# A change to a kernel

A Trainium2 kernel in Tile for eight cores. Each change is traced through the code before it is run; then its result is given, and at the end why.

## The reference

~~~python
import math
import jax, jax.numpy as jnp
from jax import lax
import numpy as np
D_MODEL = 1024
BATCH = 1
SEQ = 512
DEPTH = 1
N_META = 16
ATTN_HEADS = 4
ATTN_HEAD_DIM = 64
ATTN_VALUE_DIM = 2 * ATTN_HEAD_DIM
ATTN_WIDTH = ATTN_HEADS * ATTN_VALUE_DIM
CONV_WIDTH = D_MODEL - ATTN_WIDTH
CONV_K = 3
MIX_WIDTH = ATTN_WIDTH + CONV_WIDTH
IN_PROJ_WIDTH = 3 * ATTN_WIDTH + 3 * CONV_WIDTH
N_EXPERTS = 16
EC_CAPACITY_FACTOR = 2
D_FF_EXPERT = 2 * D_MODEL
ROPE_THETA = 10000.0
Q_BLOCK = 128
NORM_EPS = 1e-6
kernel_name = "hymba_diffattn_shortconv_ec_moe"
def rms_norm(x, g):
    xf = x.astype(jnp.float32)
    y = xf * lax.rsqrt(jnp.mean(xf * xf, axis=-1, keepdims=True) + NORM_EPS)
    return (y * g.astype(jnp.float32)).astype(x.dtype)
def rope_tables(n):
    d = ATTN_HEAD_DIM
    inv_freq = ROPE_THETA ** (-jnp.arange(0, d, 2, dtype=jnp.float32) / d)
    ang = jnp.arange(n, dtype=jnp.float32)[:, None] * inv_freq[None, :]
    ang = jnp.concatenate([ang, ang], axis=-1)
    return jnp.cos(ang), jnp.sin(ang)
def apply_rope(x, cos, sin):
    half = x.shape[-1] // 2
    x1, x2 = x[..., :half], x[..., half:]
    rot = jnp.concatenate([-x2, x1], axis=-1)
    return (x * cos + rot * sin).astype(x.dtype)
def diff_attention_group(q, k, v, lq1, lk1, lq2, lk2, subln_g, lam_init, cos, sin):
    B, L, _ = q.shape
    Lp = cos.shape[0]
    H, d = ATTN_HEADS, ATTN_HEAD_DIM
    pad = Lp - L
    q = jnp.pad(q.reshape(B, L, H, 2, d), ((0, 0), (0, pad), (0, 0), (0, 0), (0, 0)))
    k = jnp.pad(k.reshape(B, L, H, 2, d), ((0, 0), (0, pad), (0, 0), (0, 0), (0, 0)))
    v = jnp.pad(v.reshape(B, L, H, 2 * d), ((0, 0), (0, pad), (0, 0), (0, 0)))
    q = apply_rope(q.transpose(0, 2, 3, 1, 4), cos, sin)
    k = apply_rope(k.transpose(0, 2, 3, 1, 4), cos, sin)
    v32 = v.transpose(0, 2, 1, 3).astype(jnp.float32)
    lam = (jnp.exp(jnp.sum(lq1.astype(jnp.float32) * lk1.astype(jnp.float32)))
           - jnp.exp(jnp.sum(lq2.astype(jnp.float32) * lk2.astype(jnp.float32)))
           + lam_init)
    key_valid = jnp.arange(Lp) < L
    scale = d ** -0.5
    n_blk = Lp // Q_BLOCK
    qb = jnp.moveaxis(q.reshape(B, H, 2, n_blk, Q_BLOCK, d), 3, 0)
    def one_block(qi):
        s = jnp.einsum('bhiqd,bhikd->bhiqk', qi, k,
                       preferred_element_type=jnp.float32) * scale
        s = jnp.where(key_valid, s, jnp.finfo(jnp.float32).min)
        p = jax.nn.softmax(s, axis=-1)
        a = p[:, :, 0] - lam * p[:, :, 1]
        return jnp.einsum('bhqk,bhkv->bhqv', a, v32)
    o = lax.map(one_block, qb)
    o = o.transpose(1, 0, 3, 2, 4).reshape(B, Lp, H, 2 * d)[:, :L]
    o = rms_norm(o, subln_g) * (1.0 - lam_init)
    return o.reshape(B, L, ATTN_WIDTH).astype(q.dtype)
def centred_depthwise_conv(u, w):
    L = u.shape[1]
    half = CONV_K // 2
    up = jnp.pad(u, ((0, 0), (half, half), (0, 0)))
    return sum(w[j] * up[:, j:j + L] for j in range(CONV_K))
def expert_choice_ffn(h, w_router, w_gate, w_up, w_down):
    B, L, D = h.shape
    cap = EC_CAPACITY_FACTOR * L // N_EXPERTS
    def one_group(hs):
        logits = jnp.einsum('ld,de->le', hs, w_router, preferred_element_type=jnp.float32)
        aff = jax.nn.softmax(logits, axis=-1)
        g, idx = lax.top_k(aff.T, cap)
        xg = hs[idx]
        a = jnp.einsum('ecd,edf->ecf', xg, w_gate)
        u = jnp.einsum('ecd,edf->ecf', xg, w_up)
        y = jnp.einsum('ecf,efd->ecd', jax.nn.silu(a) * u, w_down)
        y = y * g[..., None].astype(y.dtype)
        out = jnp.zeros((L, D), y.dtype).at[idx.reshape(-1)].add(y.reshape(-1, D))
        return out.astype(hs.dtype)
    return lax.map(one_group, h)
def setup_float32(seed: int = 0) -> dict:
    key = jax.random.key(0)
    ks = jax.random.split(key, 20)
    f32 = jnp.float32
    nrm = lambda k, shape, s: jax.random.normal(k, shape, f32) * s
    gain = lambda k, shape: 1.0 + 0.02 * jax.random.normal(k, shape, f32)
    return {
        "x": nrm(ks[0], (BATCH, SEQ, D_MODEL), 1.0),
        "meta_tokens": nrm(ks[1], (N_META, D_MODEL), 1.0),
        "mix_norm_g": gain(ks[2], (DEPTH, D_MODEL)),
        "w_in": nrm(ks[3], (DEPTH, D_MODEL, IN_PROJ_WIDTH), D_MODEL ** -0.5),
        "conv_w": nrm(ks[4], (DEPTH, CONV_K, CONV_WIDTH), CONV_K ** -0.5),
        "lambda_q1": nrm(ks[5], (DEPTH, ATTN_HEAD_DIM), 0.1),
        "lambda_k1": nrm(ks[6], (DEPTH, ATTN_HEAD_DIM), 0.1),
        "lambda_q2": nrm(ks[7], (DEPTH, ATTN_HEAD_DIM), 0.1),
        "lambda_k2": nrm(ks[8], (DEPTH, ATTN_HEAD_DIM), 0.1),
        "attn_subln_g": gain(ks[9], (DEPTH, ATTN_VALUE_DIM)),
        "w_out": nrm(ks[10], (DEPTH, MIX_WIDTH, D_MODEL), MIX_WIDTH ** -0.5),
        "ffn_norm_g": gain(ks[11], (DEPTH, D_MODEL)),
        "w_router": nrm(ks[12], (DEPTH, D_MODEL, N_EXPERTS), D_MODEL ** -0.5),
        "w_gate": nrm(ks[13], (DEPTH, N_EXPERTS, D_MODEL, D_FF_EXPERT), D_MODEL ** -0.5),
        "w_up": nrm(ks[14], (DEPTH, N_EXPERTS, D_MODEL, D_FF_EXPERT), D_MODEL ** -0.5),
        "w_down": nrm(ks[15], (DEPTH, N_EXPERTS, D_FF_EXPERT, D_MODEL), D_FF_EXPERT ** -0.5),
        "final_norm_g": gain(ks[16], (D_MODEL,)),
    }
def reference_float32(x, meta_tokens, mix_norm_g, w_in, conv_w, lambda_q1, lambda_k1, lambda_q2,
              lambda_k2, attn_subln_g, w_out, ffn_norm_g, w_router, w_gate, w_up, w_down,
              final_norm_g):
    B = x.shape[0]
    meta = jnp.broadcast_to(meta_tokens.astype(x.dtype)[None], (B, N_META, D_MODEL))
    h = jnp.concatenate([meta, x], axis=1)
    L = h.shape[1]
    Lp = -(-L // Q_BLOCK) * Q_BLOCK
    cos, sin = rope_tables(Lp)
    splits = [ATTN_WIDTH, 2 * ATTN_WIDTH, 3 * ATTN_WIDTH,
              3 * ATTN_WIDTH + CONV_WIDTH, 3 * ATTN_WIDTH + 2 * CONV_WIDTH]
    for l in range(DEPTH):
        lam_init = 0.8 - 0.6 * math.exp(-0.3 * l)
        hn = rms_norm(h, mix_norm_g[l])
        proj = jnp.einsum('bld,dp->blp', hn, w_in[l])
        q, k, v, cx, cb, cc = jnp.split(proj, splits, axis=-1)
        attn = diff_attention_group(q, k, v, lambda_q1[l], lambda_k1[l], lambda_q2[l],
                                    lambda_k2[l], attn_subln_g[l], lam_init, cos, sin)
        conv = cb * centred_depthwise_conv(cc * cx, conv_w[l])
        mixed = jnp.concatenate([attn, conv.astype(attn.dtype)], axis=-1)
        h = h + jnp.einsum('blm,md->bld', mixed, w_out[l])
        h = h + expert_choice_ffn(rms_norm(h, ffn_norm_g[l]), w_router[l], w_gate[l],
                                  w_up[l], w_down[l])
    y = rms_norm(h, final_norm_g)
    return y[:, N_META:, :]
_drawn_inputs = setup_float32
def setup_float32(seed=0):
    import zlib
    import numpy as np
    out = dict(_drawn_inputs(seed))
    spreads = {}
    factors = {'lambda_q1': 8.0,
     'lambda_k2': 2.9,
     'attn_subln_g': 5.13,
     'ffn_norm_g': 4.893,
     'final_norm_g': 2.848}
    for name, (base, spread) in spreads.items():
        noise = np.random.default_rng([zlib.crc32(name.encode()), seed]).standard_normal(out[name].shape)
        drawn = base * np.exp(spread * noise) if base else spread * noise
        out[name] = __import__('jax').numpy.asarray(drawn.astype(out[name].dtype))
    for name, factor in factors.items():
        out[name] = (out[name] * factor).astype(out[name].dtype)
    return out
def setup_inputs():
    return {k: jnp.asarray(v).astype(jnp.bfloat16) for k, v in setup_float32(0).items()}
def reference(**inputs):
    out = reference_float32(**{k: v.astype(jnp.float32) for k, v in inputs.items()})
    return jax.tree.map(lambda v: v.astype(jnp.bfloat16), out)
~~~

## The kernel

This version passes the check below. Parts that the changes do not touch are left out, as marked.

~~~python
import contextlib
import ml_dtypes
import numpy as np
import concourse.bass as bass
from concourse import mybir
from concourse.libnrt import PhysicalAddress, get_dma_mask_from_physical, logical_to_physical_core_id
BF = mybir.dt.bfloat16
F16 = mybir.dt.float16
F32 = mybir.dt.float32
ALU = mybir.AluOpType
ACT = mybir.ActivationFunctionType
AX = mybir.AxisListType
GROUPS = [list(range(8))]
L = 528
CAP = 66
OWN = 64
OT = 80
D = 1024
KT = 8
TILES = [(16, 128), (144, 128), (272, 128), (400, 128), (0, 16)]
HALVES = [(0, 272), (272, 256)]
TINY = 1.5e-38
RING = 14
def input_shard_spec():
    ax = ("core_a", "core_b", "hbm")
    return {
        "w_gate": (None, ax, None, None),
        "w_up": (None, ax, None, None),
        "w_down": (None, ax, None, None),
    }
def _tables():
    j = np.arange(32, dtype=np.float32)
    inv = np.float32(10000.0) ** (-(2.0 * j) / np.float32(64.0))
    ang = np.arange(L, dtype=np.float32)[None, :] * inv.astype(np.float32)[:, None]
    cos = np.cos(ang).astype(np.float32)
    sin = np.sin(ang).astype(np.float32)
    esel = np.zeros((8, 32, 2, 128), dtype=np.float32)
    for c in range(8):
        for q in range(2):
            for z in range(2):
                esel[c, 16 * z + 2 * c + q, q, :] = 1.0
    return np.stack([cos, sin], axis=1), esel
def kernel(tc, ins, outs):
    nc = tc.nc
    V, S, G, T, SP = nc.vector, nc.scalar, nc.gpsimd, nc.tensor, nc.sync
# ... lines 46 to 53 left out
    def sync_dep(a, b):
        tc.add_manual_dep(
            a.ins, b.ins.name,
            mybir.DependencyInfo(mybir.DependencyClass.Sync, mybir.DependencyReason.DATA),
            reason="pace",
        )
    with contextlib.ExitStack() as es:
# ... lines 61 to 69 left out
        def big(name, dt=F32, shape=(128, 2, 512)):
            return ps2.tile(list(shape), dt, name=name, tag="big")
        def acc(name, dt=F32, shape=(128, 2, 512)):
            return psa.tile(list(shape), dt, name=name, tag="acc")
        def small(name, shape, dt=F32):
            return ps1.tile(list(shape), dt, name=name, tag="small")
        class Slab:
            def __init__(self, pool, nbytes, name, tag):
                self.ap = pool.tile([128, nbytes // 4], F32, name=name, tag=tag)[:]
                self.pos = 0
            def take(self, shape, dt=F32):
                size = 4 if dt == F32 else 2
                n = int(np.prod(shape[1:])) * size
                w = self.ap[0:shape[0], self.pos // 4:(self.pos + n + 3) // 4]
                self.pos += (n + 3) // 4 * 4
                assert self.pos <= self.ap.shape[1] * 4, (self.pos, self.ap.shape)
                w = w if dt == F32 else w.bitcast(dt)
                w = w[:, 0:n // size]
                if len(shape) == 2:
                    return w
                lab = "abcd"[:len(shape) - 1]
                kw = {ch: v for ch, v in zip(lab, shape[1:])}
                return w.rearrange("p (" + " ".join(lab) + ") -> p " + " ".join(lab), **kw)
        def rtile(name, shape, dt=F32):
            return Slab(rq, 2112, name, "rq").take(shape, dt)
        def fslab(name):
            return Slab(ring, 8192, name, "ring")
# ... lines 97 to 102 left out
        ET = mybir.EngineType
        ms.enter_context(tc.manual_schedule(engines={ET.PE, ET.Activation, ET.DVE, ET.Pool, ET.SP}))
        xown = sp.tile([128, KT, OT], BF, name="xown")
        xt = T3.take([128, 5, D], BF)
# ... lines 107 to 111 left out
        ident = cp.tile([128, 128], BF, name="ident")
        gmix = cp.tile([8, 128], BF, name="gmix")
        grow = cp.tile([32, 128], BF, name="grow")
        lamv = cp.tile([1, 4, 64], BF, name="lamv")
        eselT = cp.tile([32, 2, 128], F16, name="eselT")
        gfr = cp.tile([1, D], BF, name="gfr")
        onesr = cp.tile([1, OWN], BF, name="onesr")
        epsT = cp.tile([128, 512], BF, name="epsT")
        iotaT = cp.tile([128, CAP], BF, name="iotaT")
        warm = cp.tile([1, 8], F32, name="warm")
        ss = sp.tile([128, 5], F32, name="ss")
        dm = cp.tile([128, 512], BF, name="dm")
# ... lines 124 to 129 left out
        S.dma_start(out=gmix[:], in_=ins["mix_norm_g"].rearrange("o (k p) -> (o k) p", p=128))
        S.dma_start(out=xt[0:16, 4, :], in_=meta[:, :])
        S.activation(warm[:], warm[:], ACT.Exp)
        for i in range(4):
            SP.dma_start(out=xt[:, i, :], in_=x[128 * i:128 * i + 128, :])
        SP.dma_start(out=csT[0:32], in_=cs_d[:, :, :])
        wo_a = T3.take([128, 4, D], BF)
        wo_c = T2.take([128, 8, D], BF)
        wo = ins["w_out"][0]
        pid = nc.sync.partition_id()
        gid = nc.gpsimd.partition_id()
        def wcol(dst, off, n, mul):
            SP.dma_start(out=dst, in_=w_in[:, bass.ds(mul + off, n)].rearrange("(k p) f -> p k f", p=128))
        wcol(wqk[:, :, 0, :], 0, 64, pid * 64)
        wcol(wqk[:, :, 1, :], 512, 64, pid * 64)
        wcol(wv, 1024, 128, (pid // 2) * 128)
        for b in (2, 0, 1):
            wcol(wx[:, :, b, :], 1536 + 512 * b, 64, pid * 64)
        prev = [SP.dma_start(out=wo_a, in_=wo[0:512, :].rearrange("(h p) d -> p h d", p=128))]
        SP.dma_start(out=grow[17:20, 0:64], in_=ins["conv_w"][0][:, bass.ds(pid * 64, 64)])
        SP.dma_start(out=grow[8:16, :], in_=ins["ffn_norm_g"].rearrange("o (k p) -> (o k) p", p=128))
        SP.dma_start(out=grow[16:17, :], in_=ins["attn_subln_g"][:, :])
        prev.append(SP.dma_start(out=wo_c[0:64], in_=wo[512:1024, :].rearrange("(r p) d -> p r d", p=64)))
        gu = {}
        wdt = {}
        def paced(dst, src):
            d = SP.dma_start(out=dst, in_=src)
            depth = 4 if len(prev) < 2 + 4 * RING else 8
            if len(prev) > depth:
                sync_dep(d, prev[-depth])
            prev.append(d)
# ... lines 161 to 181 left out
        def stream():
            for j in range(24):
                yield from load(j)
            while True:
                yield
# ... lines 187 to 189 left out
        def load_to(n):
            while loaded[0] < min(int(4 * n), 96):
                next(pieces)
                loaded[0] += 1
        wr16 = rtile("wr16", [16, 64, 16], BF)
        smalls = [
            (wr16, ins["w_router"][0].rearrange("(a p) e -> a p e", p=64)),
            *((lamv[:, i, :], ins[n][:, :]) for i, n in enumerate(("lambda_q1", "lambda_q2", "lambda_k1", "lambda_k2"))),
            (eselT[:], esel_d[bass.ds(pid, 1), :, :, :].rearrange("o p a b -> (o p) a b")),
            (gfr[:], ins["final_norm_g"][None, :]),
        ]
        for i, (dst, src) in enumerate(smalls):
            load_to((i + 2) / 2)
            SP.dma_start(out=dst, in_=src)
        load_to(RING - 7)
        def zero_bank(ap, m, n):
            T.matmul(ap, zz[:, 0:m], zz[:, 0:n], start=True, stop=False)
        zz = cp.tile([1, 512], BF, name="zz")
        neghalf = cp.tile([128, 8], F32, name="neghalf")
        onesf = cp.tile([128, 128], F32, name="onesf")
        onesb = cp.tile([128, 1], BF, name="onesb")
        Kc = cp.tile([128, 4], F32, name="Kc")
        identf = cp.tile([128, 128], F32, name="identf")
        identh = cp.tile([128, 128], F16, name="identh")
# ... lines 214 to 219 left out
        epsb = cp.tile([128, 1], F32, name="epsb")
# ... lines 221 to 247 left out
        def dummy(t, n, w=512):
            for _ in range(n):
                T.matmul(t[:, 0, 0:w], dm[:, 0:128], dm[:, 0:w], start=True, stop=True)
# ... lines 251 to 254 left out
        rstd = sp.tile([128, 5], F32, name="rstd")
        gm = cp.tile([128, KT], F32, name="gm")
        g1 = cp.tile([128, KT], F32, name="g1")
        g2 = cp.tile([128, KT], F32, name="g2")
# ... lines 259 to 264 left out
        def row_rstd(c):
            G.tensor_scalar(rstd[:, c], ss[:, c], 1.0 / D, 1e-6, op0=ALU.mult, op1=ALU.add)
            G.tensor_tensor(rstd[:, c], rstd[:, c], neghalf[:, c], op=ALU.pow)
        def table_rows(t):
            for n in (32, 64):
                G.tensor_copy(t[n:2 * n], t[0:n])
        gps = big("gps", BF, (128, 8))
        for i in (0, 1, 2, 4, 3):
# ... lines 273 to 284 left out
            dummy(dacc, (0, 1, 1, 4, 1)[i])
        row_rstd(slice(0, 3))
        table_rows(cosT)
        row_rstd(slice(3, 5))
        table_rows(sinT)
        def compare_tables():
            G.iota(iotaT[:], [[1, CAP]], base=0, channel_multiplier=0, allow_small_or_imprecise_dtypes=True)
            G.memset(epsT[:], TINY)
            G.affine_select(epsT[:, 0:128], epsT[:, 0:128], [[1, 128]], ALU.is_gt, 0.0, base=0, channel_multiplier=-1)
            for i in (1, 2, 3):
                e3 = epsT[:, 128 * i:128 * i + 128].rearrange("p (a b) -> p a b", b=16)
                G.affine_select(e3, e3, [[16, 8], [0, 16]], ALU.is_ge, 0.0, base=15, channel_multiplier=-1)
        def qk_split(k):
            src = wqk[:, k].rearrange("p t (h j) -> p t h j", h=2)
            V.tensor_scalar(wqh[:, k].rearrange("p (h t j) -> p t h j", h=2, t=2), src, g1[:, k:k + 1], None, op0=ALU.mult)
            S.activation(wql[:, k].rearrange("p (h t j) -> p t h j", h=2, t=2), src, ACT.Copy, scale=g2[:, k:k + 1])
# ... lines 301 to 303 left out
        def proj1(dst, hb, w, first, last):
            h0, hn_ = HALVES[hb]
            for k in range(KT):
                T.matmul(dst(hb), w[:, k, :], xT[:, k, h0:h0 + hn_], start=(first and k == 0), stop=(last and k == KT - 1))
# ... lines 308 to 323 left out
        cosR, sinR = cosT, sinT
        for hb, (h0, hn_) in enumerate(HALVES):
            hs = slice(h0, h0 + hn_)
            S.copy(Rb[:, hs], Rps[:, hb, 0:hn_])
            G.tensor_tensor(sinR[:, hs], Rb[:, hs], sinT[:, hs], op=ALU.mult)
# ... lines 329 to 331 left out
        for k in range(KT):
            S.activation(wcc[:, k, 64:128], wx[:, k, 2, :], ACT.Copy, scale=g2[:, k:k + 1])
        for hb, (h0, hn_) in enumerate(HALVES):
            hs = slice(h0, h0 + hn_)
            t1, t2 = rt[hb], rt2[hb]
            V.tensor_tensor(t1[:, 0:hn_], qkp[:, hb, 0:hn_], cosR[:, hs], op=ALU.mult)
# ... lines 338 to 349 left out
        mx = sp.tile([128, 5], BF, name="mx")
        def vproj(i):
            t0, n = TILES[i]
            m = 0
            for w in (wvh, wvl):
                for k in range(KT):
                    T.matmul(vps[:n, vsl[i], :], xT[:, k, t0:t0 + n], w[:, k, :], start=(m == 0), stop=(m == 15))
                    m += 1
        def maxpass(i):
            t0, n = TILES[i]
            sps = big("sps")
            for hv in range(2):
                T.matmul(sps[:n, hv, 0:264], qhi[:, t0:t0 + n], ksh[:, 264 * hv:264 * hv + 264], start=True, stop=True)
            V.reduce_max(mx[:n, i:i + 1], sps[:n, :, 0:264], axis=AX.XY)
# ... lines 364 to 367 left out
        vproj(4)
        for i, (t0, n) in enumerate(TILES):
            S.activation(vh[:n, i, 0:128], vps[:n, vsl[i], :], ACT.Copy, scale=rstd[:n, i:i + 1])
        for k in range(KT):
# ... lines 372 to 376 left out
        proj1(ccd, 1, wcc, True, True)
        for i, (t0, n) in enumerate(TILES):
            V.scalar_tensor_tensor(vl[:n, i, :], vps[:n, vsl[i], :], rstd[:n, i:i + 1], vh[:n, i, 0:128], op0=ALU.mult, op1=ALU.subtract)
        maxpass(3)
# ... lines 381 to 383 left out
        proj1(xbd, 0, wch, True, False)
        for hb, (h0, hn_) in enumerate(HALVES):
            hs = slice(h0, h0 + hn_)
            V.tensor_tensor(qlo[:, hs], rt[hb][:, 0:hn_], qhi[:, hs], op=ALU.subtract)
            for b in (0, 64):
# ... lines 389 to 391 left out
        mrow = big("mrow")
        for i, (t0, n) in enumerate(TILES):
            hb, c0 = (0, t0) if t0 < 272 else (1, t0 - 272)
            T.matmul(mrow[0:1, hb, c0:c0 + n], mx[:n, i:i + 1], ident[:n, :n], start=True, stop=True)
        for hb, (h0, hn_) in enumerate(HALVES):
            V.tensor_scalar(qhi[32:33, h0:h0 + hn_], mrow[0:1, hb, 0:hn_], -1.0 / 256, None, op0=ALU.mult)
        proj1(xbd, 1, wch, True, False)
        for hb, (h0, hn_) in enumerate(HALVES):
            hs = slice(h0, h0 + hn_)
            S.copy(cv[:, hs], ccps[hb][64:128, 0:hn_])
        G.tensor_copy(xown[:, :, 0:64], xT[:, :, bass.ds(gid * 64 + 16, 64)])
# ... lines 403 to 405 left out
        def oac(i):
            return oA[:, i, :] if i < 3 else oB[:] if i == 3 else o4
        def scores(i):
            t0, n = TILES[i]
            sps = big("sps")
            for hv in range(2):
                cs = slice(264 * hv, 264 * hv + 264)
                T.matmul(sps[:n, hv, 0:264], ksh[:, t0:t0 + n], qlo[:, cs], start=True, stop=False)
                T.matmul(sps[:n, hv, 0:264], ksh[:, t0:t0 + n], qhi[:, cs], start=False, stop=False)
                T.matmul(sps[:n, hv, 0:264], klsh[:, t0:t0 + n], qhi[:, cs], start=False, stop=True)
            pfs[i] = rtile("pf", [128, L])
            two = lambda t: t.rearrange("p (a b) -> p a b", a=2)
            S.activation(two(ph[:n, i, :]), sps[:n, :, 0:264], ACT.Exp, scale=0.125)
            S.activation(two(pfs[i])[:n], sps[:n, :, 0:264], ACT.Exp, scale=0.125)
        pfs = {}
        def pl_sub(i):
            n = TILES[i][1]
            V.tensor_tensor(pl[:n, i, :], pfs[i][:n, :], ph[:n, i, :], op=ALU.subtract)
        def pv_part(i, qi, last=False):
            t0, n = TILES[i]
            q0, qn = TILES[qi]
            o = oac(qi)
            qs = slice(q0, q0 + qn)
            if not last:
                T.matmul(o[:qn], ph[:n, i, qs], vh[:n, i, :], start=False, stop=False)
                T.matmul(o[:qn, 0:128], ph[:n, i, qs], vl[:n, i, :], start=False, stop=False)
            else:
                T.matmul(o[:qn], pl[:n, i, qs], vh[:n, i, :], start=False, stop=(i == 4 and qi in (2, 3, 4)))
        def pv(i):
            for grp in ((0, 1, 2), (3,)) if i == 4 else ((0, 1, 2, 3),):
                for last in (False, True):
                    for qi in grp:
                        pv_part(i, qi, last)
        def cc_evac(hb):
            h0, hn_ = HALVES[hb]
            hs = slice(h0, h0 + hn_)
            V.tensor_tensor(ccs[:, hs], ccps[hb][0:64, 0:hn_], cv[:, hs], op=ALU.add)
            G.tensor_tensor(ccs[:, hs], ccs[:, hs], R2[:, hs], op=ALU.mult)
        def u_evac(hb):
            h0, hn_ = HALVES[hb]
            hs = slice(h0, h0 + hn_)
            V.tensor_tensor(up[:, 1 + h0:1 + h0 + hn_], xbp[0:64, hb, 0:hn_], ccs[:, hs], op=ALU.mult)
        cc_evac(0)
# ... lines 449 to 453 left out
        gcol = cp.tile([128, 32], F32, name="gcol")
# ... lines 455 to 471 left out
        wrg = cp.tile([128, KT, 16], F32, name="wrg")
        lprod = cp.tile([1, 2, 64], F32, name="lprod")
# ... lines 474 to 476 left out
        lsum = cp.tile([1, 2], F32, name="lsum")
        V.reduce_sum(lsum[:], lprod[:], axis=AX.X)
        lexp = cp.tile([1, 2], F32, name="lexp")
        S.activation(lexp[:], lsum[:], ACT.Exp)
        nlam1 = cp.tile([1, 1], F32, name="nlam1")
        nlam = cp.tile([OT, 1], F32, name="nlam")
        pl_sub(2)
        scores(3)
        for hb, (h0, hn_) in enumerate(HALVES):
            hs = slice(h0, h0 + hn_)
            V.tensor_tensor(ccs[:, hs], xbp[64:128, hb, 0:hn_], cv[:, hs], op=ALU.mult)
        cvx = ccs[:, 16:L].rearrange("p (a b) -> p a b", a=8)
# ... lines 489 to 508 left out
        rc = sp.tile([128, 5], F32, name="rc")
        om = Slab(rq, 2112, "om", "rq").take([OT, 128])
        with tc.collective(replica_groups=GROUPS, shared_outs=[crx, orx], sems=3) as cc:
            i1 = cc.remote_dma_broadcast_einops(crx, chl, remote_sem=cc.sems[0], rearrange="R p S f -> S p R f")
            cc.wait_inc(cc.sems[0], i1, acquire=[crx])
            osv = osb[0:64].rearrange("p (i h) v -> p i h v", h=2)
            V.reciprocal(rc[0:16, 4:5], o4[0:16, 128:129])
            S.activation(om[64:80], o4[0:16, 0:128], ACT.Copy, scale=rc[0:16, 4:5])
            V.reciprocal(rc[:, 0:3], oA[:, :, 128])
            def o_evac(h):
                hs = slice(64 * h, 64 * h + 64)
                V.tensor_tensor(osv[:, 0:3, h, :], oA[hs, :, 0:128], rc[hs, 0:3].unsqueeze(2).to_broadcast([64, 3, 128]), op=ALU.mult)
            o_evac(0)
            V.reciprocal(rc[:, 3:4], oB[:, 128:129])
            o_evac(1)
            for h in range(2):
                hs = slice(64 * h, 64 * h + 64)
                S.activation(osv[:, 3, h, :], oB[hs, 0:128], ACT.Copy, scale=rc[hs, 3:4])
            i3 = cc.remote_dma_broadcast_einops(orx[64:80], om[64:80], remote_sem=cc.sems[2], repeat="R p f -> S p R f")
            i2 = cc.remote_dma_broadcast_einops(orx[0:64], osb[0:64], remote_sem=cc.sems[1], rearrange="R p S f -> S p R f")
            cc.wait_inc(cc.sems[2], i3, acquire=[orx[64:80]])
            cc.wait_inc(cc.sems[1], i2, acquire=[orx[0:64]])
        S.activation(warm[:], warm[:], ACT.Sqrt)
        load_to(RING)
# ... lines 533 to 536 left out
        for dc in range(KT):
            ds = slice(128 * dc, 128 * dc + 128)
            for r in range(8):
                T.matmul(hpv(dc), wo_c[:, r, ds], crx[:, r, :], start=False, stop=False)
# ... lines 541 to 547 left out
        def router_rows(es):
            for e in es:
                for h in range(2):
                    T.matmul(wrp[64 * h:64 * h + 64, e, :], wr16[:, :, e], ident[0:16, h:16:2], start=True, stop=True)
# ... lines 552 to 556 left out
        oss = sp.tile([OT, 4], F32, name="oss")
# ... lines 558 to 578 left out
        for a in (0, 2):
# ... lines 580 to 582 left out
            for dc in range(KT):
                ds = slice(128 * dc, 128 * dc + 128)
                for w in (oh, ol):
                    for h in (a, a + 1):
                        T.matmul(hpv(dc), wo_a[:, h, ds], w[:, h, :], start=False, stop=(w is ol and h == 3 and dc in (3, 7)))
        afl = sp.tile([32, L], F16, name="afl")
        afx = afl[:, 16:L].rearrange("q (g r p) -> q g r p", g=4, r=8)
        e2 = contextlib.ExitStack()
        cc = e2.enter_context(tc.collective(replica_groups=GROUPS, shared_outs=[afx, hnF], sems=2))
        V.tensor_tensor(wrg[:].rearrange("p k e -> p e k"), wrp, gcol[:, 8:16].unsqueeze(1).to_broadcast([128, 16, KT]), op=ALU.mult)
        h2T = sp.tile([128, KT, OT], F32, name="h2T")
# ... lines 594 to 601 left out
        h2s = sp.tile([128, 2, OT], F32, name="h2s")
        lmx = sp.tile([OT, 1], F32, name="lmx")
        lgm = sp.tile([OT, 16], F32, name="lgm")
# ... lines 605 to 617 left out
        hr = sp.tile([OT, 1], F32, name="hr")
# ... lines 619 to 621 left out
        aex = sp.tile([OT, 16], F32, name="aex")
        asum = sp.tile([OT, 1], F32, name="asum")
        S.activation(aex[:], lgm[:], ACT.Exp, scale=hr[:], accum_out=asum[:])
        arc = sp.tile([OT, 1], F32, name="arc")
        V.reciprocal(arc[:], asum[:])
        arcs = sp.tile([OT, 1], F32, name="arcs")
        a2 = sp.tile([OT, 2, 16], F16, name="a2")
# ... lines 629 to 633 left out
        afT = sp.tile([32, OWN], F16, name="afT")
        V.tensor_copy(afT[:], afp[:, 0:OWN])
        V.tensor_copy(afl[:, 0:16], afp[:, OWN:OT])
        gf = sp.tile([OWN, D], BF, name="gf")
# ... lines 638 to 643 left out
        for b in range(2):
            S.activation(hn[:, 512 * b:512 * b + 512], htp[:OWN, b, :], ACT.Copy, scale=hr[:OWN])
        h2N = sp.tile([OWN, D], F32, name="h2N")
        S.copy(h2N[:], htp[:OWN].rearrange("p a b -> p (a b)"))
        S.activation(warm[:], warm[:], ACT.Silu)
        xg = []
        def gather(e, gps_):
            for dc in range(KT):
                for g in range(4):
                    T.matmul(
                        gps_[dc // 4][:, CAP * (dc % 4):CAP * (dc % 4) + CAP], hnF[:, g, 128 * dc:128 * dc + 128],
                        oneh[:, e, g, :], start=(g == 0), stop=(g == 3),
                    )
        def gather_evac(e, gps_):
            xge = sp.tile([128, KT, CAP], BF, name=f"xg{e}")
            for b in range(2):
                V.tensor_tensor(
                    xge[:, 4 * b:4 * b + 4, :], gps_[b].rearrange("p (a f) -> p a f", a=4),
                    gcol[:, 8 + 4 * b:12 + 4 * b].unsqueeze(2).to_broadcast([128, 4, CAP]), op=ALU.mult,
                )
            xg.append(xge)
        hTs = []
        one = small
        def gate_up(e, fb):
            gp = one("gup", [128, 4, CAP])
            for q, nm in enumerate(("w_gate", "w_up")):
                for c in range(2):
                    for k in range(KT):
                        T.matmul(gp[:, 2 * q + c, :], gu[nm, e, fb][:, k, 128 * c:128 * c + 128], xg[e][:, k, :], start=(k == 0), stop=(k == KT - 1))
            sg = rp.tile([128, 2, CAP], F32, name="sg")
            S.activation(sg[:], gp[:, 0:2, :], ACT.Silu)
            V.tensor_tensor(hTs[e][:, 2 * fb:2 * fb + 2, :], gp[:, 2:4, :], sg[:], op=ALU.mult)
        DM = (4, 2, 2, 1, 0, 2, 2)
        with e2:
            i1 = cc.remote_dma_broadcast_einops(afx, afT[:], remote_sem=cc.sems[0], repeat="R q (g p) -> S q g R p", sizes={"g": 4})
            i2 = cc.remote_dma_broadcast_einops(hnF, hn, remote_sem=cc.sems[1], repeat="R (g p) f -> S (R p) g f", sizes={"g": 4})
            cc.wait_inc(cc.sems[0], i1, acquire=[afx])
            cc.wait_inc(cc.sems[1], i2, acquire=[hnF])
            rkt = acc("rkt")
            dacc2 = rkt[:, 1:2, :]
            dummy(dacc2, DM[0])
            cps = small("cps", [128, 40])
            cpa = cps[:, 0:8].rearrange("p (i j) -> p i j", j=2)
            for i in range(4):
                T.matmul(cpa[:, i, :], afl[:, 16 + 128 * i:144 + 128 * i], eselT[:, :, 0], start=True, stop=True)
            for j in range(2):
                T.matmul(cps[:, 8 + 16 * j:24 + 16 * j], eselT[:, j, :], afl[:, 0:16], start=True, stop=True)
            rpss = [big("rps0", F32, (128, 512)), small("rps1", [128, 512])]
            for j in range(2):
                T.matmul(rpss[j][:], eselT[:, j, :], afl[:, 16:L], start=True, stop=True)
            acm = sp.tile([128, 40], F32, name="acm")
            V.tensor_copy(acm[:], cps[:])
            acol = acm[:, 0:8].rearrange("p (i j) -> p i j", j=2)
            mcm = rtile("mcm", [128, 2, 4, 17])
            for j in range(2):
                G.tensor_copy(mcm[:, j, :, 16], Kc[:])
            kcm = sp.tile([128, 2, 4], F32, name="kcm")
            for j in range(2):
                for i in range(4):
                    G.tensor_scalar(mcm[:, j, i, 0:16], acm[:, 8 + 16 * j:24 + 16 * j], acol[:, i, j:j + 1], None, op0=ALU.is_ge)
            cmp_ = Slab(sp, 10560, "T4b", "T4").take([128, 2, 4, 512], BF)
            rs = sp.tile([128, 2, 4], F32, name="rs")
            rsh = sp.tile([128, 2, 4], F16, name="rsh")
            rkb = sp.tile([128, 2, 4], BF, name="rkb")
            def rank_cmp(j, i):
                w = 512 - 128 * i
                V.scalar_tensor_tensor(
                    cmp_[:, j, i, 0:w], rpss[j][:, 128 * i:512], acol[:, i, j:j + 1], epsT[:, 0:w],
                    op0=ALU.subtract, op1=ALU.is_lt, accum_out=rs[:, j, i:i + 1],
                )
            def rank_add(j, i):
                for g in range(i + 1, 4):
                    c0 = 128 * (g - i)
                    T.matmul(rkps[j][:, g:g + 1], cmp_[:, j, i, c0:c0 + 128], onesb[:], start=False, stop=False)
            def rank_sum(j):
                T.matmul(rkps[j], identh[:], rsh[:, j, :], start=False, stop=True)
                V.tensor_copy(rkb[:, j, :], rkps[j])
                V.tensor_tensor(
                    oneh[:, j], iotaT[:, 0:CAP].unsqueeze(1).to_broadcast([128, 4, CAP]),
                    rkb[:, j, :].unsqueeze(2).to_broadcast([128, 4, CAP]), op=ALU.is_equal,
                )
            rkps = [rkt[:, 0, 4 * j:4 * j + 4] for j in range(2)]
            zero_bank(rkps[0], 128, 4)
            xg0p = [big(f"xg0p{b}", F32, (128, 4 * CAP))[:] for b in range(2)]
            dummy(dacc2, DM[1])
            for i in range(4):
                rank_cmp(0, i)
                rank_add(0, i)
                if i < 3:
                    dummy(dacc2, DM[2 + i])
            V.reduce_sum(kcm[:, 0], mcm[:, 0], axis=AX.X)
            V.tensor_tensor(rsh[:, 0, :], kcm[:, 0], rs[:, 0, :], op=ALU.subtract)
            rank_sum(0)
            dummy(dacc2, DM[5])
            gather(0, xg0p)
            for i in range(3):
                rank_cmp(1, i)
            dummy(dacc2, DM[6])
            gather_evac(0, xg0p)
            rank_cmp(1, 3)
            V.reduce_sum(kcm[:, 1], mcm[:, 1], axis=AX.X)
            V.tensor_tensor(rsh[:, 1, :], kcm[:, 1], rs[:, 1, :], op=ALU.subtract)
            hTs.append(rtile("hT0", [128, 16, CAP], BF))
            gate_up(0, 0)
            gate_up(0, 1)
            zero_bank(rkps[1], 128, 4)
            for i in range(3):
                rank_add(1, i)
            rank_sum(1)
        acs.close()
        psm = es.enter_context(tc.psum_pool(name="psm", bufs=2))
        psn = es.enter_context(tc.psum_pool(name="psn", bufs=1))
        def bank(tag, shape, dt=F32, name=None):
            return psn.tile(list(shape), dt, name=name or tag, tag=tag)
        def one(name, shape, dt=F32):
            return psm.tile(list(shape), dt, name=name, tag="one")
        T4 = Slab(sp, 10560, "T4c", "T4")
        sT = T4.take([128, 2, 4, 128], F16)
        yS = [T4.take([128, D], BF) for _ in range(2)]
        jk = T4.take([OWN, 512], BF)
        jk2 = T4.take([OWN, 256], BF)
        rslab = Slab(ring, 8192, "rv", "ring")
        cslab = Slab(ring, 8192, "cs", "ring")
        sc = cslab.take([128, 2, 4, CAP], F16)
        E = cslab.take([128, 4, OWN], BF)
        T3 = Slab(sp, 18432, "T3h", "T3")
        hA = T3.take([OWN, 768])
        hG = T3.take([OWN, 512])
        cq = sp.tile([OWN, 4], F32, name="cq")
        c3 = sp.tile([OWN, 1], F32, name="c3")
        V.memset(cq[:, 3:4], 1e-6)
        cols = sp.tile([OWN, 1], F32, name="cols")
        fr = sp.tile([OWN, 1], F32, name="fr")
        for j in range(2):
            G.tensor_tensor(sc[:, j], oneh[:, j], acol[:, :, j].unsqueeze(2).to_broadcast([128, 4, CAP]), op=ALU.mult)
        G.memset(E, 0.0)
        eye = sp.tile([128, 16], F32, name="eye")
        V.reduce_sum(eye[:], ident[:].rearrange("q (r p) -> q p r", p=16), axis=AX.X)
        for g in range(4):
            G.tensor_copy(E[:, g, 16 * g:16 * g + 16], eye[:])
        yTs = {}
        G.memset(sT[64:128], 0.0)
        for t in yS:
            G.memset(t[64:128, :], 0.0)
        def down(e, q, mid=None):
            yT = yTs[e, q] = rp.tile([128, 2, CAP], BF, name="yT")
            ytp = one("ytp", [128, 2, CAP])
            for dc in range(2):
                if dc == 1 and mid:
                    mid()
                for fc in range(16):
                    T.matmul(ytp[:, dc, :], wdt[e, q][:, fc, 128 * dc:128 * dc + 128], hTs[e][:, fc, :], start=(fc == 0), stop=(fc == 15))
            V.tensor_copy(yT[:], ytp[:])
        def rows(e, q):
            ytr = bank("ytr", (CAP, 256), BF)
            for dc in range(2):
                T.transpose(ytr[:, 128 * dc:128 * dc + 128], yTs[e, q][:, dc, :], ident[:])
            V.tensor_copy(yS[e][0:CAP, 256 * q:256 * q + 256], ytr[:])
        rv = {}
        ct = {}
        def scatter(q, gs=range(4)):
            if gs[0] == 0:
                ct[q] = [bank(t, (128, 2, 256)) for t in ("ctA", "ctB")]
            for g in gs:
                for e in range(2):
                    T.matmul(ct[q][g // 2][:, g % 2, :], sT[:, e, g, :], yS[e][:, 256 * q:256 * q + 256], start=(e == 0), stop=(e == 1))
        def scatter3(e, gs):
            for g in gs:
                T.matmul(ct[3][g][:], sT[:, e, g, :], yS[e][:, 768:1024], start=(e == 0), stop=(e == 1))
        def evac_a(q):
            V.tensor_scalar(csb[q % 2][:, 0:2, :], ct[q][0][:], 1.0 / 1024, None, op0=ALU.mult)
        def send(q):
            cs = csb[q % 2]
            def put(g0, g1, sem):
                i1 = cc.remote_dma_broadcast_einops(rv[q][:, g0:g1], cs[:, g0:g1], remote_sem=cc.sems[sem], rearrange="R (S p) g f -> S (R p) g f")
                cc.wait_inc(cc.sems[sem], i1, acquire=[rv[q][:, g0:g1]])
            if q < 3:
                S.activation(cs[:, 2:4, :], ct[q][1][:], ACT.Copy, scale=1.0 / 1024)
                put(0, 4, q)
            else:
                for g in (0, 2):
                    V.tensor_scalar(cs[:, g, :], ct[q][g][:], 1.0 / 1024, None, op0=ALU.mult)
                    S.activation(cs[:, g + 1, :], ct[q][g + 1][:], ACT.Copy, scale=1.0 / 1024)
                    put(g, g + 2, 3 + g // 2)
        cm = {}
        def reduce(q):
            for g in range(4):
                T.matmul(cm[q], E[:, g, :], rv[q][:, g, :], start=(g == 0 and q < 3), stop=(g == 3))
        def free(n):
            load_to(RING + 6 + max(0, n - 2))
        xg1p = [bank(f"ct{b}", (128, 4 * CAP)) for b in "AB"]
        for fb in range(2, 4):
            gate_up(0, fb)
        gather(1, [t[:] for t in xg1p])
        gather_evac(1, [t[:] for t in xg1p])
        for q in range(4):
            rv[q] = rslab.take([128, 4, 256], BF)
        csb = [cslab.take([128, 4, 256], BF) for _ in range(2)]
        fall = Slab(sp, 16384, "T2c", "T2").take([OWN, 8, D], BF)
        G.memset(fall, 0.0)
        with tc.collective(replica_groups=GROUPS, shared_outs=[*rv.values(), fall], sems=13) as cc:
            for fb in range(4, 8):
                gate_up(0, fb)
                free(fb + 1)
            for q in range(4):
                down(0, q, (lambda: rows(0, q - 1)) if q else None)
                free(9 + q)
            hTs.append(rtile("hT1", [128, 16, CAP], BF))
            for fb in range(8):
                gate_up(1, fb)
                free(13 + fb)
                if fb == 0:
                    rows(0, 3)
            stp = [bank(f"ct{b}", (CAP, 4, 128), F16) for b in "AB"]
            for j in range(2):
                for g in range(4):
                    T.transpose(stp[j][:, g, :], sc[:, j, g, :], identh[:])
                (V.tensor_copy, S.copy)[j](sT[0:CAP, j], stp[j][:])
            S.activation(warm[:], warm[:], ACT.Sqrt)
            down(1, 0)
            down(1, 1, lambda: rows(1, 0))
            scatter(0)
            evac_a(0)
            send(0)
            rows(1, 1)
            scatter(1)
            evac_a(1)
            send(1)
            down(1, 2)
            yl = [one("yl0", [128, CAP]), bank("cm01", (128, CAP), F32, "yl1")]
            def last(c):
                for dc in range(2):
                    for fc in range(4 * c, 4 * c + 4):
                        T.matmul(yl[dc][:], wdt[1, 3][:, fc, 128 * dc:128 * dc + 128], hTs[1][:, fc, :], start=(fc == 0), stop=(fc == 15))
            last(0)
            last(1)
            rows(1, 2)
            last(2)
            scatter(2, (0, 1))
            evac_a(2)
            last(3)
            yT = yTs[1, 3] = rp.tile([128, 2, CAP], BF, name="yT")
            for dc in range(2):
                S.copy(yT[:, dc, :], yl[dc][:])
            scatter(2, (2, 3))
            rows(1, 3)
            send(2)
            ct[3] = [bank("ctC", (128, 256)), bank("cm2", (128, 256)), one("ct3a", [128, 256]), one("ct3b", [128, 256])]
            scatter3(0, range(4))
            scatter3(1, range(4))
            send(3)
            for q, t in enumerate(("cm01", "ctB", "ctA", "ytr")):
                cm[q] = bank(t, (OWN, 256), F32, f"cmq{q}")[:]
            cm3 = cm[3]
            zero_bank(cm3, OWN, 256)
            S.copy(cm3, h2N[:, 768:1024])
            for q in range(3):
                qs = slice(256 * q, 256 * q + 256)
                reduce(q)
                V.tensor_tensor(hA[:, qs], cm[q], h2N[:, qs], op=ALU.add)
                if q < 2:
                    S.activation(jk[:, 0:256], hA[:, qs], ACT.Square, scale=1.0 / 32, accum_out=cq[:, q:q + 1])
                    G.tensor_tensor(hG[:, qs], hA[:, qs], gf[:, qs], op=ALU.mult)
                else:
                    V.scalar_tensor_tensor(jk2, hA[:, qs], 1.0 / 1024, hA[:, qs], op0=ALU.mult, op1=ALU.mult, accum_out=cq[:, 2:3])
            V.reduce_sum(cols[:], cq[:], axis=AX.X)
            reduce(3)
            S.activation(jk[:, 256:512], cm3, ACT.Square, scale=1.0 / 32, accum_out=c3[:])
            S.activation(fr[:], c3[:], ACT.Sqrt, bias=cols[:, 0:1])
            V.reciprocal(fr[:], fr[:])
            fo = rtile("fo", [OWN, D], BF)
            o2 = out[0].rearrange("(r p) d -> p r d", p=OWN)
            S.activation(fo[:, 0:512], hG[:, 0:512], ACT.Copy, scale=fr[:, 0:1])
            V.scalar_tensor_tensor(fo[:, 768:1024], cm3, fr[:, 0:1], gf[:, 768:1024], op0=ALU.mult, op1=ALU.mult)
            V.scalar_tensor_tensor(fo[:, 512:768], hA[:, 512:768], fr[:, 0:1], gf[:, 512:768], op0=ALU.mult, op1=ALU.mult)
            parts = [(slice(r, r+1), slice(0, D)) for r in range(8)]
            for arm in tc.SwitchCoreId([ET.Pool], n=256):
                rank = arm.logical % 8
                first = arm.logical - rank
                dst = logical_to_physical_core_id(first, arm.node_id_4, trn_type="TRN2")
                pa = PhysicalAddress.from_phys(dst)
                legal = get_dma_mask_from_physical(arm.pa.phys, dst)
                senders = [logical_to_physical_core_id(first + r, arm.node_id_4, trn_type="TRN2") for r in range(8)]
                incs = [get_dma_mask_from_physical(p, dst).bit_count() for p in senders]
                for q in (3, 2, 0, 1):
                    qs = slice(256 * q, 256 * q + 256)
                    part = rank
                    cc.remote_dma(
                        fall[:, rank, qs], fo[:, qs], remote_sem=cc.sems[5 + part], pid=pa.pnc, routing_id=pa.rid,
                        dma_engine_mask=legal,
                    )
                if rank == 0:
                    for part, (rs, cs) in enumerate(parts):
                        n = 4 * sum(incs[rs])
                        cc.wait_inc(cc.sems[5 + part], n, acquire=[fall[:, rs, cs]])
        ms.close()
        SP.dma_start(out=o2[:, 0, :], in_=fo[:])
        for eng, (rs, cs) in zip((S, S, S, S, SP, SP, SP, SP), parts):
            eng.dma_start(out=o2[:, rs, cs], in_=fall[:, rs, cs])
~~~

## The check

Each version is built for the chip and then run in the instruction-level simulator with its race detector on. The run must end, and the outputs must be finite and agree with the reference within bounds. A version can fail by a data race, a semaphore race, a deadlock, NaN or inf, wrong values, a read of memory that it has not written, or a refusal by the build. The simulator fills memory that was never written with NaN and refuses most reads of bytes that still belong to an earlier tile. Tile gives a tile its slot at its first write; tiles of one tag take their slots in the order in which the code first writes them, while other ready work may be reordered; a deadlock over slots is found when the kernel is built. The race detector takes semaphore waits and drains, with what follows from them, as order. Queue order serves between TensorE's matmuls and transposes, except in the row-tile case below; on another engine it does not order a compute instruction's write after an earlier compute instruction's read, whatever the distance. It also counts as data races, when nothing orders them, two engines on one PSUM bank and 32-partition quadrant, reads included; two matmuls from different row tiles of one tiling mode into one bank and quadrant; and two Pool instructions in which different Q7 cores both read or both write the same 16 partitions, the cores being counted from each operand's start partition. A wait on an engine's compute instruction covers its earlier compute instructions. Most reads of SBUF or PSUM bytes last written under another tensor's name are refused, padding included.

## Change 1, to the kernel above

~~~diff
--- before.py
+++ after.py
@@ -938,5 +938,5 @@
                         cc.wait_inc(cc.sems[5 + part], n, acquire=[fall[:, rs, cs]])
         ms.close()
         SP.dma_start(out=o2[:, 0, :], in_=fo[:])
-        for eng, (rs, cs) in zip((S, S, S, S, SP, SP, SP, SP), parts):
+        for eng, (rs, cs) in zip((S,S,SP,SP,S,S,SP,SP), [parts[i] for i in (2,1,6,4,0,1,2,3)]):
             eng.dma_start(out=o2[:, rs, cs], in_=fall[:, rs, cs])
~~~

### Trace

1. The diff has one hunk, in the closing loop after `ms.close()`. The engine tuple goes from `(S, S, S, S, SP, SP, SP, SP)` to `(S,S,SP,SP,S,S,SP,SP)`, and the second argument of `zip` from `parts` to `[parts[i] for i in (2,1,6,4,0,1,2,3)]`. It touches the DRAM output through `o2`, the SBUF tile `fall`, and the S and SP DMA queues. No pool tag, PSUM bank, shape or explicit semaphore changes.

2. What a part is: `parts = [(slice(r, r+1), slice(0, D)) for r in range(8)]`, so part r is (r:r+1, 0:1024). `o2 = out[0].rearrange("(r p) d -> p r d", p=OWN)` has shape [64, 8, 1024], so part r covers output rows 64r to 64r+63 at full width. Eight parts tile the 512 rows exactly once.

3. The loop by hand, before: S stores parts 0, 1, 2, 3 and SP stores 4, 5, 6, 7. After, zip pairs eight with eight:
 - trip 0: S, part 2
 - trip 1: S, part 1
 - trip 2: SP, part 6
 - trip 3: SP, part 4
 - trip 4: S, part 0
 - trip 5: S, part 1
 - trip 6: SP, part 2
 - trip 7: SP, part 3

 The set stored is {0, 1, 2, 3, 4, 6}. Parts 1 and 2 are stored twice; parts 5 and 7 are not stored at all.

4. Are parts 5 and 7 stored elsewhere? The only other printed write to `out` is `SP.dma_start(out=o2[:, 0, :], in_=fo[:])`, which covers part 0, output rows 0 to 63. The remote sends target `fall[:, rank, qs]`, an SBUF tile, not DRAM. So output rows 320 to 383 and 448 to 511 get no printed write on any core. The definition of `out` lies in left-out lines; nothing printed suggests an earlier fill, and a full store of the result before the final norm could not exist there. The question stays open as a failure: bytes never written hold NaN in the simulator.

5. Is that a read inside the kernel of unwritten memory? No instruction reads `out`; `fall` is covered by `G.memset(fall, 0.0)` and then by the arrivals. The kernel therefore reads nothing unwritten, and the unwritten rows come to light only when the output is examined. The symptom is non-finite output, not a refused read.

6. Do the repeated stores race? Part 2 goes out on S at trip 0 and on SP at trip 6; part 1 twice on S. The Trainium skill's DMA page says two DMAs through one queue are not ordered in completion, so queue order alone would not serve. However, Tile records write-after-write through each tensor's access history and emits the semaphore waits. The existing pair, `o2[:, 0, :]` from `fo` on SP and then part 0 from `fall` on S, is a write-after-write on the same output across two queues and needs the same tracking. The new pairs are plain Tile DMAs with the same declared output, so each later one waits for the earlier one's completion. This suspicion closes on Tile's dependency tracking, with a little doubt left.

7. Are the `fall` sources ready? On rank 0, for each part the loop computes `n = 4 * sum(incs[rs])` and calls `cc.wait_inc(cc.sems[5 + part], n, acquire=[fall[:, rs, cs]])`, covering all eight parts. Every new store reads a part r:r+1 at 0:D that one of those acquires names. On other ranks `fall` holds the memset zeros. Repeating a read of part 1 or 2 adds only reads. This closes.

8. Can anything block? The stores are tail instructions; no later instruction consumes them, and the two new write-after-write waits point backward in program order (trip 5 on trip 1, trip 6 on trip 0). No cycle forms. DMAs from S and SP are both HWDGE, with 64 partitions, contiguous 2 KiB rows and no cast or transpose, so the operands stay legal.

9. Weighing: the certain fault is coverage. On every schedule parts 5 and 7 of the output, 128 of 512 rows, are never stored. The possible race on the doubled parts is closed by Tile's tracking, and no hang or build refusal shows. Since unwritten memory is NaN-filled, the forecast is a run that ends with NaN in output rows 320–383 and 448–511; wrong finite values would be seen only if the output buffer began as zeros.

Verdict before the run: it produces NaN or inf (chance of passing: 2 in 100).

### Result

The version gave wrong values.

~~~text
AssertionError: relative error 4.999846e-01 > 2e-2
assert 0.49998458067585133 < 0.02
~~~

## Trying a fix

Steps 3 and 4 found it: parts 5 and 7, 128 of 512 rows, get no store. Two of eight about equal row blocks lost as zeros give a relative error near sqrt(2/8) = 0.5, matching 4.999846e-01. The repeated 1 and 2 must become 5 and 7.

~~~diff
--- before.py
+++ after.py
@@ -939,4 +939,4 @@
         ms.close()
         SP.dma_start(out=o2[:, 0, :], in_=fo[:])
-        for eng, (rs, cs) in zip((S,S,SP,SP,S,S,SP,SP), [parts[i] for i in (2,1,6,4,0,1,2,3)]):
+        for eng, (rs, cs) in zip((S,S,SP,SP,S,S,SP,SP), [parts[i] for i in (2,1,6,4,0,5,7,3)]):
             eng.dma_start(out=o2[:, rs, cs], in_=fall[:, rs, cs])
~~~

The index list becomes a permutation of 0 to 7, so every output row is stored once from `fall`, while the interleaved engines and new order stay. Each source part is named by its own acquire. The only overlapping store is part 0 after the one from `fo`, as in the passing kernel, and the doubled stores vanish. No tile, semaphore or count changes, so little risk remains. Chance of passing: 97 in 100.

The patched version passed the check.

The run confirms that storing each of the eight parts of `fall` once closes the fault; that the unstored rows read as zeros stays an inference, and the patched version was not run on a chip. The patch cures the fault and adds no order. It gives up only the repeated stores of parts 1 and 2; the engine tuple and trips 0 to 4 and 7 stay as the change set them. No other printed place needs the same mending.

## Why change 1 failed

The rule that decides the case comes from the code: every block of `o2` needs a store. Block 0 also gets one from `fo`; blocks 1 to 7 get theirs only from the closing loop, so the indices given to `zip` have to cover at least 1 to 7. Before the change the loop walked `parts` itself, which lists each block once, so no index list could leave a block out.

A chip would be harmed too (not run): no instruction stores the two blocks there either, so the output holds whatever the buffer held before.

The trace in hindsight. Steps 3 and 4 found the real cause. The wrong turn is in steps 4, 5 ("The symptom is non-finite output") and 9: "bytes never written hold NaN in the simulator" was carried over to the kernel's output in DRAM without a printed line that says the fill covers that buffer. The check states the fill for memory generally; the finite error disagrees with applying it to `out`. Step 9 itself named the alternative, "wrong finite values would be seen only if the output buffer began as zeros", and ranked it second. Nothing in the printed code settles the buffer's initial value, but the size of the error for zeros could have been estimated beforehand.

Step 4's remark that a full earlier store "could not exist there" was an inference, not a line. Step 6's closing of the doubled stores is consistent with the failing run, which reports no race. The patched version has no doubled stores of parts 1 and 2, so its pass does not test that point.

To carry over. When a change reorders output stores through an index list, check that the list, together with any store outside the loop, covers every block. A permutation of the blocks does; in a list no longer than the number of blocks, each repeated index leaves another out. If blocks are missing, do not assume that an unstored output buffer shows NaN; it may read as finite and give wrong values.
